# One hybrid layer step: attention, spatial gating, feed-forward, prompt and sample rows

A Trainium2 kernel in Tile, and a series of changes to it. Each change is traced through the code, then its result is given.

The kernel projects prompt and sample rows through `w_in`, forms a layer-normed spatial gate and attention outputs, and ends with an output projection and a gated feed-forward. Matrices are split into high and low float32r halves, so TensorE adds products of halves in PSUM while ScalarE, VectorE and GpSimd scale, split, normalise and gate. Almost all of the first part is written as events, `at(step, phase, fn, ...)`, which are ordered by step, then by phase, then by the order of registration. Tiles of one tag share `bufs` slots, and a tile holds its slot from its first write until its last accessor; semaphores between engines are generated from these accesses. The `g` rows go through `layer_norm`, `gate_split`, `gates`, `gates_u` and `gated`, four token tiles to a group.

## The inputs

The reference program's inputs, by name, type and shape:

~~~text
x_prompt: float32 [1, 2048, 1024]
x_sample: float32 [8, 4, 1024]
cache_k_win: float32 [1, 8, 2048, 8, 64]
cache_v_win: float32 [1, 8, 2048, 8, 64]
norm1_g: float32 [1, 1024]
w_in: float32 [1, 1024, 2560]
sgu_ln_g: float32 [1, 512]
sgu_ln_b: float32 [1, 512]
sgu_w: float32 [1, 8, 128, 128]
sgu_b: float32 [1, 8, 128]
w_out: float32 [1, 1024, 1024]
norm2_g: float32 [1, 1024]
w_gate: float32 [1, 1024, 2816]
w_up: float32 [1, 1024, 2816]
w_down: float32 [1, 2816, 1024]
rel_bias: float32 [32, 8]
final_g: float32 [1024]
~~~

## The kernel

This version passes the check below. Parts that the changes do not touch are left out, as marked.

~~~python
import math
from contextlib import ExitStack
import numpy as np
import concourse.bass as bass
import concourse.tile as tile
from concourse import mybir
from concourse._compat import with_exitstack
from concourse.masks import make_identity
F32 = mybir.dt.float32
F32R = mybir.dt.float32r
AF = mybir.ActivationFunctionType
OP = mybir.AluOpType
AX = mybir.AxisListType
ET = mybir.EngineType
PSUM = bass.MemoryType.PSUM
DRAM = bass.MemoryType.DRAM
P = 128
T = 2048
NT = T // P
D = 1024
KD = D // P
H = 8
C = 64
DA = 512
FF = 2816
NF = FF // P
SB = 8
ST = 4
SR = SB * ST
WB = 2048
EPS = 1e-6
BIG = 3.0e38
SL = 352
def dap(t, offset, pattern):
    return bass.AP(tensor=t.tensor, offset=t.offset + offset, ap=pattern)
class Plan:
    PHASES = ("early", "exp", "low", "scores", "turn", "mid", "values", "out", "misc", "store")
    def __init__(self):
        self.events = []
        self.n = 0
    def at(self, step, phase, fn, *args):
        self.events.append((step, self.PHASES.index(phase), self.n, fn, args))
        self.n += 1
# ... lines 44 to 49 left out
def hymba_step(ctx: ExitStack, tc: tile.TileContext, A: dict, O: dict):
    nc = tc.nc
    sync, act, dve, pool, pe = nc.sync, nc.scalar, nc.vector, nc.gpsimd, nc.tensor
    consts = ctx.enter_context(tc.tile_pool(name="consts", bufs=1))
    psum = ctx.enter_context(tc.tile_pool(name="psum", bufs=2, space=PSUM))
    dram = ctx.enter_context(tc.tile_pool(name="dram", bufs=1, space=DRAM))
    left, low, right = ExitStack(), ExitStack(), ExitStack()
    pairs = ExitStack()
    psum_s = pairs.enter_context(tc.tile_pool(name="psum_s", bufs=2, space=PSUM))
    turn = [0, 0, 0, 0]
    pool_ = {}
    ring = [0, 1]
    def ps_s():
        return psum_s.tile([P, 2, 512], F32, name="ps_s", tag="s", bufs=2)
    def bank(which):
        return psum.tile([P, 512], F32, name="ps_%s%d" % ("ttoo"[which], which), tag="b%d" % which, bufs=1)
    def ps_m(which=None):
        if which is None:
            turn[3] = which = (turn[3] + 1) % 4
        return pool_["pm"].tile([P, 512], F32, name="ps_m%d" % which, tag="m%d" % which, bufs=1)
    def ps_o():
        turn[1] ^= 1
        return bank(2 + turn[1])
    def ps_t(which=None):
        if which is None:
            turn[0] = (turn[0] + 1) % len(ring)
            which = ring[turn[0]]
        return bank(which)
    def ps_a():
        turn[2] = (turn[2] + 1) % 3
        return bank(turn[2])
    qk_d = dram.tile([2, 2, DA, T], F32, name="qk_d")
    v_d = dram.tile([T, DA], F32, name="v_d")
    cat_d = dram.tile([D, T], F32, name="cat_d")
    CP = 4
    f_d = dram.tile([H, 8, CP, 512], F32, name="f_d")
    l12_d = dram.tile([H, 768], F32, name="l12_d")
    l3_d = dram.tile([H, 256], F32, name="l3_d")
    b_d = dram.tile([H, P, 768], F32, name="b_d")
    cs_d = dram.tile([SR, D], F32, name="cs_d")
    zs_d = dram.tile([3, SR, DA], F32, name="zs_d")
    ab_d = dram.tile([NF, 7, P, 512], F32, name="ab_d")
    ident = consts.tile([P, P], F32, name="ident")
    make_identity(nc, ident)
    g1c = consts.tile([P, KD], F32, name="g1c")
    g2c = consts.tile([P, KD], F32, name="g2c")
    rstd = consts.tile([P, NT], F32, name="rstd")
    rstdn = consts.tile([P, NT], F32, name="rstdn")
    def small(tag, width, bufs, rows=P):
        return consts.tile([P, width], F32, name=tag, tag=tag, bufs=bufs)[:rows]
# ... lines 100 to 124 left out
    rp = right.enter_context(tc.tile_pool(name="rp", bufs=1, side="right"))
    def zn_tile():
        return rp.tile([P, 512], F32, name="zn", tag="zn", bufs=3)
    def pair_tile(dtype=F32R):
        return rp.tile([P, 2, 512], dtype, name="pair", tag="pair", bufs=2)
    def wide_tile(name):
        return rp.tile([P, 4, 512], F32R, name=name, tag="wide", bufs=2)
    def raw_tile():
        return rp.tile([P, 512], F32, name="raw", tag="raw", bufs=RAW)
    RAW = 3
    xp = left.enter_context(tc.tile_pool(name="xp", bufs=8))
    wp = left.enter_context(tc.tile_pool(name="wp", bufs=8))
    gate_stack = ExitStack()
    gp = gate_stack.enter_context(tc.tile_pool(name="gp", bufs=1, side="right"))
    sp = left.enter_context(tc.tile_pool(name="sp", bufs=1))
    def big_raw():
        return gp.tile([P, KD, P], F32, name="xr", tag="xr", bufs=2)
    def quad_tile():
        return gp.tile([P, 4, DA], F32, name="un", tag="un", bufs=2)
    xT = {}
    def x_load(t):
        xT[t, "r"] = r = big_raw()
        sync.dma_start(r, A["x_promptT"][:, t * P:(t + 1) * P].rearrange("(k p) t -> p k t", p=P))
    def x_split(t, eng_lo=None):
        xh = xp.tile([P, KD, P], F32R, name="xh", tag="xh")
        xl = xp.tile([P, KD, P], F32R, name="xl", tag="xl")
        split_sb(xh, xl, xT.pop((t, "r")), eng_lo=eng_lo)
        xT[t] = (xh, xl)
    ORDER = ("qkugv", "ugqkv")
    COL = {"q": 0, "k": DA, "v": 2 * DA, "u": 3 * DA, "g": 4 * DA}
    W = {}
    def w_load(n):
        half, ki, k = n // (5 * KD), n // KD % 5, n % KD
        c0 = COL[ORDER[half][ki]]
        W[n, "r"] = r = raw_tile()
        sync.dma_start(r, A["w_in"][k * P:(k + 1) * P, c0:c0 + 512])
    def w_high(n):
        k = n % KD
        wh = wp.tile([P, 512], F32R, name="wh", tag="wh")
        act.activation(wh, W[n, "r"], AF.Copy, scale=g1c[:, k:k + 1])
        W[n] = (wh, None)
    def w_low(n):
        r, k, wh = W.pop((n, "r")), n % KD, W[n][0]
        wl = wp.tile([P, 512], F32R, name="wl", tag="wl")
        dve.scalar_tensor_tensor(wl, r, g1c[:, k:k + 1], wh.bitcast(F32), op0=OP.mult, op1=OP.subtract)
        W[n] = (wh, wl)
    def w_split(n):
        w_high(n)
        w_low(n)
    ss = gp.tile([P, NT], F32, name="ss")
    xn = {}
    def norm1_load(t):
        xn[t] = quad_tile()[:, 0:2]
        sync.dma_start(xn[t], A["x_prompt"][t * P:(t + 1) * P, :].rearrange("p (a b) -> p a b", a=2))
    def norm1_square(t):
        x = xn.pop(t)
        act.activation(x, x, AF.Square, accum_out=ss[:, t:t + 1])
    def norm1_scale(a, b):
        rstd_of(rstd[:, a:b], ss[:, a:b], D, P, b - a)
        dve.tensor_scalar(rstdn[:, a:b], rstd[:, a:b], -0.125, None, op0=OP.mult)
    wg_h = gp.tile([P, H, P], F32R, name="wg_h")
    wg_l = gp.tile([P, H, P], F32R, name="wg_l")
    sgb = gp.tile([P, H], F32, name="sgb")
    lng = gp.tile([P, DA], F32, name="lng")
    lnb = gp.tile([P, DA], F32, name="lnb")
    wbd = gp.tile([SR, H, SR], F32, name="wbd")
    sgbs = gp.tile([SR, H], F32, name="sgbs")
    cms = gp.tile([SR, SR], F32, name="cms")
    mask = {}
    def gate_loads():
        mask["w"] = big_raw()
        sync.dma_start(mask["w"], A["sgu_wT"])
# ... lines 197 to 201 left out
        dve.memset(wbd, 0.0)
        sync.dma_start(sgbs, dap(A["sgu_bT"], 0, [[0, SB], [H, ST], [1, H]]))
        sync.dma_start(cms, A["causal_s"])
    def gate_diagonal(b):
        sync.dma_start(wbd[b * ST:(b + 1) * ST, :, b * ST:(b + 1) * ST], A["sgu_wT"][0:ST, :, 0:ST])
    def gate_masks():
        dve.tensor_mul(mask["w"], mask["w"], mask["c"].unsqueeze(1).broadcast_to([P, H, P]))
        split_sb(wg_h, wg_l, mask["w"])
        dve.tensor_mul(wbd, wbd, cms.unsqueeze(1).broadcast_to([SR, H, SR]))
    xs = consts.tile([P, KD, 2 * SR], F32R, name="xs", tag="cats").rearrange("p k (a b) -> p k a b", a=2)
    rstds = gp.tile([2 * SR, 2], F32, name="rstds")
    sss = gp.tile([2 * SR, 1], F32, name="sss")
    vns = gp.tile([SR, DA], F32, name="vns")
# ... lines 215 to 226 left out
    GROUPS = ((0, 1, 2), (3, 4, 5), (6, 7))
# ... lines 228 to 249 left out
    def scaled(key, ps, t):
        zn[key, t] = z = zn_tile()
        act.activation(z, ps, AF.Copy, scale=(rstdn if key == "q" else rstd)[:, t:t + 1])
    def scaled_g(ps, t):
        zn["g", t] = ps
        act.activation(ps, ps, AF.Copy, scale=rstd[:, t:t + 1])
    def gate_tile(t):
        zn["g", t] = z = zn_tile()
        return z
# ... lines 259 to 268 left out
    def store_transposed(which, t):
        thl = zn.pop((which, t)).rearrange("p z (a t) -> p z a t", a=4)
        for z in range(2):
            sync.dma_start(qk_d[which, z, :, t * P:(t + 1) * P].rearrange("(a p) t -> p a t", p=P), thl[:, z].bitcast(F32))
    def store_rows(key, t):
        sync.dma_start(O[key + "p"][t * P:(t + 1) * P, :], zn[key, t])
    def store_values(t):
        sync.dma_start(v_d[t * P:(t + 1) * P], zn["v", t])
# ... lines 277 to 284 left out
    def layer_norm_b(rows, v):
        r = small("ln_r", 1, 3, rows)
        act.activation(r, v, AF.Sqrt)
        return r
    def layer_norm_c(dst, src, rows, mv, v, r):
        newton(r, v)
        dve.scalar_tensor_tensor(dst, src, mv[:, 0:1], lng[:rows], op0=OP.subtract, op1=OP.mult)
    def layer_norm_d(src, rows, r):
        act.activation(src, src, AF.Copy, scale=r)
        pool.tensor_add(src, src, lnb[:rows])
    def layer_norm(e, key, src, rows, dst=None):
        d = {}
        at(e, "turn", lambda: d.update(src=src(), mv=layer_norm_a(src(), rows)))
        at(e + 1, "early", lambda: d.update(r=layer_norm_b(rows, d["mv"][1])))
        at(e + 1, "turn", lambda: layer_norm_c(dst() if dst else src(), d["src"], rows, *d["mv"], d["r"]))
        at(e + 2, "early", lambda: layer_norm_d(src(), rows, d["r"]))
    def gate_split(t):
        if t % 4 == 0:
# ... lines 303 to 305 left out
    def scaled_u(ps, t):
        if t % 4 == 0:
            un[t // 4] = quad_tile()
        act.activation(un[t // 4][:, t % 4], ps, AF.Copy, scale=rstd[:, t:t + 1])
# ... lines 310 to 324 left out
    def gated(g, ct):
        pt = zn["so", g, ct] = ps_t()
        for n in range(4):
            pe.transpose(pt[:, n * P:(n + 1) * P], un[g][:, n, ct * P:(ct + 1) * P], ident)
    def gated_copy(g, ct):
        pt = zn["so", g, ct]
        zn["so", g, ct] = so = gp.tile([P, 512], F32, name="so", tag="so", bufs=2)
        act.activation(so, pt, AF.Copy)
    def store_gated(g, ct):
        sync.dma_start(cat_d[ct * P:(ct + 1) * P, g * 512:(g + 1) * 512], zn.pop(("so", g, ct)))
# ... lines 335 to 346 left out
    def sample_store(kind):
        z = zn["s", kind]
        sync.dma_start(zs_d["qkv".index(kind)], z)
        if kind != "q":
            sync.dma_start(dap(O[kind + "s"], (WB - ST) * DA, [[WB * DA, SB], [DA, ST], [1, DA]]), z)
    def sample_gate():
        z = zn["s", "g"]
# ... lines 354 to 362 left out
    rb = gp.tile([33, H], F32, name="rb")
    bias_s = gp.tile([P, 3, 1, ST * H], F32, name="bias_s")
    tb = {}
    def table_loads():
        dve.memset(rb, 1.0)
        sync.dma_start(rb[0:32, :], A["rel_bias"])
        tb["12"] = big_raw().rearrange("p a b -> p (a b)")
        sync.dma_start(tb["12"][0:33, 0:768], A["oh12"])
        sync.dma_start(tb["12"][0:33, 768:1024], A["oh3"])
    def table(c0, n, dst):
        pt = ps_t()
        pe.matmul(pt[0:H, 0:n], rb, tb["12"][0:33, c0:c0 + n], start=True, stop=True)
        l_ = zn_tile()[0:H, 0:n]
        act.activation(l_, pt[0:H, 0:n], AF.Copy, scale=-1.0)
        sync.dma_start(dst, l_)
    def table_spread():
        sync.dma_start(b_d[:, :, 0:640], dap(l12_d, 127, [[768, H], [-1, P], [1, 640]]))
        sync.dma_start(b_d[:, :, 640:768], dap(l3_d, 127, [[256, H], [-1, P], [1, P]]))
    def sample_table_load():
        tb["s"] = [big_raw().rearrange("p (a b) t -> p a b t", a=2)[0:33] for _ in range(2)]
        for a in range(3):
            sync.dma_start(tb["s"][a // 2][:, a % 2], A["ohs"][:, a * ST:(a + 1) * ST, :])
    def sample_table():
        pt = ps_t()
        for a in range(3):
            for t in range(ST):
                i = a * ST + t
                pe.matmul(pt[:, i * H:(i + 1) * H], tb["s"][a // 2][:, a % 2, t, :], rb, start=True, stop=True)
        dve.tensor_copy(bias_s.rearrange("p a b c -> p (a b c)"), pt[:, 0:96])
    NFAR, NMID = 96, 96
    S = sp.tile([P, 3, SB, ST * H], F32, name="S_s")
    sel = sp.tile([P, ST], F32, name="sel")
    unit = {}
    def unit_load(key, src, zi, u, b, t):
        tag, bufs = (("kv", 4), ("kv", 4), ("kn", 2))[u] if zi == 1 else ("kv", 4) if u == 0 else ("qv", 3) if u == 1 and t < 3 else ("pr", 3)
        x = sp.tile([P, DA], F32, name=tag, tag=tag, bufs=bufs)
# ... lines 399 to 410 left out
    def query_load(b, t):
        unit["q", b, t] = q = sp.tile([P, DA], F32, name="qb", tag="qv", bufs=3)
        act.dma_start(q, dap(zs_d, (b * ST + t) * DA, [[0, P], [1, DA]]))
    def key_unit(b, t, u, eng):
        x, n = unit["k", b, 2] if u == 2 else unit.pop(("k", b, t, u))
        q = unit["q", b, t]
        pr = sp.tile([P, DA], F32, name="pr", tag="pr", bufs=3)
        eng.tensor_mul(pr[0:n], x[0:n], q[0:n])
        unit["pr", b, t, u] = (pr, n)
    def key_sum(b, t, u):
        pr, n = unit.pop(("pr", b, t, u))
        dve.reduce_sum(S[0:n, u, b, t * H:(t + 1) * H], pr[0:n].rearrange("p (h c) -> p h c", h=H), axis=AX.X)
    def sample_start():
        dve.memset(S, 0.0)
        sync.dma_start(sel, A["sel"])
    def values_start():
        z = sp.tile([P, DA], F32, name="z", tag="kn", bufs=2)
        unit["z"] = z[:, 0:3 * P].rearrange("p (u t m) -> p u t m", u=3, t=ST)
        dve.memset(z, 0.0)
        unit["hm"] = sp.tile([P, DA], F32, name="hm", tag="kn", bufs=2)
        sync.dma_start(unit["hm"], A["headmask"])
    def sample_bias():
        dve.tensor_add(S, S, bias_s.broadcast_to([P, 3, SB, ST * H]))
    def softmax_a(bg):
        pt = ps_t()
        for u in range(3):
            pe.transpose(pt[:, u * P:(u + 1) * P], S[:, u, bg * 4:bg * 4 + 4, :].rearrange("p b t -> p (b t)"), ident)
        nm = small("nm", 3, 2)
        pp = S[:, :, bg * 4:bg * 4 + 4, :].rearrange("p u b t -> p u (b t)")
        dve.tensor_reduce(nm[:, 0:1], pt[:, 0:3 * P], axis=AX.X, op=OP.max)
        dve.tensor_scalar(nm[:, 1:2], nm[:, 0:1], -1.0, None, op0=OP.mult)
        unit["p", bg] = (pp, nm, pt)
    def softmax_e(bg):
        pp, nm, pt = unit["p", bg]
        act.activation(pp, pt[:, 0:3 * P].rearrange("p (u t) -> p u t", u=3), AF.Exp, bias=nm[:, 1:2], accum_out=nm[:, 2:3])
    def softmax_b(bg):
        pp, nm, _ = unit["p", bg]
        dve.reciprocal(nm[:, 2:3], nm[:, 2:3])
        dve.tensor_scalar(pp, pp, nm[:, 2:3], None, op0=OP.mult)
    def softmax_c(bg):
        pp, _, _ = unit.pop(("p", bg))
        pt = ps_t()
        for u in range(3):
            pe.transpose(pt[:, u * P:(u + 1) * P], pp[:, u], ident)
        unit["pT", bg] = pT = sp.tile([P, 3, 4, ST, H], F32, name="pT", tag="pT", bufs=1)
        act.activation(pT.rearrange("p u b t h -> p (u b t h)"), pt[:, 0:3 * P], AF.Copy)
    def probabilities(b):
        dve.tensor_copy(unit["z"][:, :, :, 0:H], unit["pT", b // 4][:, :, b % 4])
# ... lines 459 to 464 left out
    def sample_out_a():
        unit["om"] = om = sp.tile([P, DA], F32, name="om", tag="pr", bufs=3)
        dve.tensor_mul(om, unit["po"], unit["hm"])
    def sample_out_b():
        unit["pa"] = pa = ps_t()
        pe.matmul(pa[0:ST, :], sel, unit["om"], start=True, stop=True)
    def sample_out_c(b):
        unit["ao"] = ao = zn_tile()[0:ST]
        act.activation(ao, unit["pa"][0:ST, :], AF.Copy)
        sync.dma_start(cs_d[b * ST:(b + 1) * ST, 0:DA], unit["ao"])
    sync.dma_start(g1c, A["norm1_c"])
    sync.dma_start(g2c, A["norm2_c"])
    def x_half(t, z):
        xT[t, z] = r = sp.tile([P, DA], F32, name="kv", tag="kv", bufs=4).rearrange("p (k t) -> p k t", k=4)
        if z == 0:
            xT[t] = (xp.tile([P, KD, P], F32R, name="xh", tag="xh"), xp.tile([P, KD, P], F32R, name="xl", tag="xl"))
        sync.dma_start(r, A["x_promptT"][z * 512:(z + 1) * 512, t * P:(t + 1) * P].rearrange("(k p) t -> p k t", p=P))
    def x_half_split(t, z):
        ks = slice(z * 4, z * 4 + 4)
        xh, xl = xT[t]
        split_sb(xh[:, ks], xl[:, ks], xT.pop((t, z)), eng_lo=pool if t else dve)
    B0 = 240
    w_first = [wide_tile("w0"), wide_tile("w1")]
    first = [("w", 0), ("x", 0, 0), ("w", 1), ("w", 2), ("w", 3), ("x", 1, 0), ("x", 2, 0), ("w", 4), ("x", 0, 1), ("w", 5), ("x", 1, 1),
             ("w", 6), ("x", 2, 1), ("w", 7)]
    act.activation(small("rs_v", 1, 4), ident[:, 0:1], AF.Copy)
    for n in range(len(first) + 4):
        if n >= 4:
            (w_split if first[n - 4][0] == "w" else x_half_split)(*first[n - 4][1:])
        if n < len(first):
            if first[n][0] == "w":
                k = first[n][1]
                W[k, "r"] = w_first[k // 4][:, k % 4].bitcast(F32)
                sync.dma_start(W[k, "r"], A["w_in"][k * P:(k + 1) * P, 0:512])
            else:
                x_half(*first[n][1:])
    for n in range(KD, 2 * 5 * KD):
        need = n // KD * 24 + n % KD
        at(need - 9, "misc", w_load, n)
        at(need - 6, "early", w_high, n)
        at(need - 6, "mid", w_low, n)
    for t, s0, s1 in ((3, -1, 1), (4, 0, 2), (5, 2, 5), (6, 6, 10), (7, 8, 13)):
        at(s0, "misc", x_load, t)
        at(s1, "out", x_split, t, pool if t > 4 else dve)
    for j in range(8):
        s0 = 105 + 4 * j if j < 3 else 117 + 3 * (j - 3) if j < 6 else 127 + 3 * (j - 6)
        at(s0 - 3, "misc", x_load, 8 + j)
        at(s0 + 2, "out", x_split, 8 + j, dve if j % 2 else pool)
    n1 = [(0, 3), (1, 4), (3, 6), (4, 11), (7, 12), (11, 14), (14, 17), (16, 19)] + [(18 + 3 * i, 22 + 3 * i) for i in range(8)]
    for t, (a, b) in enumerate(n1):
        at(a, "misc", norm1_load, t)
        at(b, "misc", norm1_square, t)
    for s0, a, b in ((7, 0, 3), (15, 3, 6), (21, 6, 8), (46, 8, 16)):
        at(s0, "early", norm1_scale, a, b)
    at(12, "misc", sample_load)
    at(15, "out", sample_split)
    at(42, "misc", gate_loads)
    for b in range(SB):
        at(44 + b, "misc", gate_diagonal, b)
    at(54, "out", gate_masks)
    at(56, "misc", table_loads)
    at(60, "turn", table, 0, 512, l12_d[:, 0:512])
    at(61, "turn", table, 512, 256, l12_d[:, 512:768])
    at(62, "turn", table, 768, 256, l3_d)
    at(63, "misc", sample_table_load)
    at(65, "misc", table_spread)
    at(70, "turn", sample_table)
    V0 = 168
    for s0, r in ((V0 - 1, [0]), (170, [0, 3]), (B0, [0, 1])):
        at(s0, "early", lambda r=r: ring.__setitem__(slice(None), r))
    for half in range(2):
        for ki, kind in enumerate(ORDER[half]):
            for gi, tiles in enumerate(GROUPS):
# ... lines 538 to 549 left out
                for j, tj in enumerate(tiles):
                    t = half * 8 + tj
                    e, ph = e0 + 2 * j, "out"
                    if last:
                        e, ph = e0, "early"
                    elif third:
                        e, ph = (e0 + 2 * j + 2, "out") if j < 2 else (e0, "early")
                    ps = lambda key=key, j=j: outs[key][j]
                    if kind == "u":
# ... lines 559 to 564 left out
                    if kind in "qk":
                        which = "qk".index(kind)
                        at(e + 1, "turn", transposed, which, kind, t)
                        if kind == "k":
                            at(e + 1, "store", store_rows, kind, t)
                        at(e + 2, "early", transposed_split, which, t)
                        at(e + 2, "store", store_transposed, which, t)
                    elif kind == "v":
                        at(e + 1, "store", store_values, t)
                        at(e + 1, "store", store_rows, kind, t)
                    else:
                        layer_norm(e + 1, t, lambda t=t: zn["g", t], P, lambda t=t: gate_tile(t))
                        f = e + 4 + (3 if tj in (4, 5) else 0)
                        at(f, "turn", gate_split, t)
                        if tj % 4 == 3:
                            g = t // 4
                            for x in range(4):
                                at(f + 2 + x, "turn", gates, g, x)
                                at(f + 3 + x, "early", gates_u, g, x)
                            for x in range(4):
                                at(f + 6 + x, "turn", gated, g, x)
                                at(f + 7 + x, "early", gated_copy, g, x)
                                at(f + 7 + x, "store", store_gated, g, x)
                if half == 0 and gi == 2:
# ... lines 589 to 591 left out
                    elif kind == "g":
                        layer_norm(e0 + 7, "s", lambda: zn["s", "g"], SR)
                        at(e0 + 14, "turn", sample_gate)
    at(30, "misc", sample_start)
    EARLY = 3
    key_runs = [[(b, t, u) for u in (1, 2)] for b in range(EARLY) for t in range(ST)]
    key_runs += [[(b, t, u) for u in range(3 if b >= EARLY else 1)] for b in range(SB) for t in range(ST)]
    i = 0
    for run in key_runs:
        for j, (b, t, u) in enumerate(run):
            s0 = 36 + i if i < 8 * EARLY else 60 + int((i - 8 * EARLY) * 4 / 3)
            if j == 0:
                if t == 0 and run[-1][2] == 2:
                    at(s0 - 2, "misc", unit_load, ("k", b, 2), A["cache_k"], 1, 2, b, 0)
                at(s0 - 2, "misc", query_load, b, t)
            if u < 2:
                at(s0 - 3, "misc", unit_load, ("k", b, t, u), A["cache_k"], 1, u, b, t)
            at(s0, "out", key_unit, b, t, u, pool if u == 1 or u == 2 and b >= EARLY else dve)
            at(s0 + 1, "out", key_sum, b, t, u)
            i += 1
    at(159, "early", sample_bias)
    at(159, "out", values_start)
    for bg in range(2):
        s0 = V0 - 8 + bg * 32
        at(s0, "turn", softmax_a, bg)
        at(s0 + 1, "early", softmax_e, bg)
        at(s0 + 3, "early", softmax_b, bg)
        at(s0 + 5, "turn", softmax_c, bg)
    for b in range(SB):
        s0 = V0 + 8 * b
        at(s0, "early", probabilities, b)
        for i, (u, t) in enumerate([(u, t) for u in range(2) for t in range(ST)] + [(2, 0)]):
            at(s0 + i - 6 + (i > 3), "misc", unit_load, ("v", b, u, t), A["cache_v"], 2, u, b, t)
        for u in range(3):
            at(s0 + 1 + 2 * u, "out", value_round, b, u)
        at(s0 + 6, "early", sample_out_a)
        at(s0 + 8, "turn", sample_out_b)
        at(s0 + 9, "early", sample_out_c, b)
    plan.run(190)
    gate_stack.close()
    ro = right.enter_context(tc.tile_pool(name="ro", bufs=1, side="right", reuse_waits="tile"))
    hev_stack = ExitStack()
    hev = hev_stack.enter_context(tc.tile_pool(name="hev", bufs=1, side="right", reuse_waits="tile"))
    def hsmall(tag, width, bufs, rows=P):
        return ro.tile([P, width], F32, name=tag, tag=tag, bufs=bufs)[:rows]
    def row_tile(name):
        return ro.tile([P, D], F32, name=name, tag="row", bufs=2)
    heads, loads, sts, fs, obs, o3s, spare = {}, {}, {}, {}, {}, {}, {}
    def value_tile(n):
        if n % 4 == 1:
            return hev.tile([P, NT, 2, C], F32, name="ve", tag="v", bufs=1)
        return hv.tile([P, NT, 2, C], F32, name="v", tag="v", bufs=3)
# ... lines 644 to 649 left out
    def load_head(h):
        d = heads[h] = {}
        qk = hev if h % 2 == 0 else hod
        for nm, w_, parts in (("qh", 0, (0, 0)), ("k", 1, (0, 1)), ("ql", 0, (1, 1))):
            t_ = d[nm] = qk.tile([P, T], F32R, name=nm, tag="qk", bufs=3)
# ... lines 655 to 677 left out
    def band_scores(it):
        d, st, n = it["d"], it["st"], it["n"]
        k0 = max(0, n - 4)
        nk = n + 1 - k0
        w = nk * P
# ... lines 683 to 693 left out
    def band_bias(it):
        d, st, n, s, c0, w = (it[x] for x in ("d", "st", "n", "s", "c0", "w"))
        it["e"] = e = ap_.tile([P, 640], F32, name="e", tag="e", bufs=3)
        dve.tensor_tensor_reduce(e[:, 0:w], s[:, c0:c0 + w], d["b12"][:, 640 - w:640], 1.0, BIG,
                                 OP.add, OP.min, st[:, 0, n:n + 1])
    def band_exp(it):
        e, st, n, w = it["e"], it["st"], it["n"], it["w"]
        act.activation(e[:, 0:w], e[:, 0:w], AF.Exp, bias=st[:, 0, n:n + 1], scale=-1.0,
                       accum_out=st[:, 1, n:n + 1])
    def band_turn(it):
        n, e, k0, nk, grp = it["n"], it["e"], it["k0"], it["nk"], it["grp"]
        G, j = n // 4, n % 4
        if j == 0:
            grp["p"] = ap_.tile([P, 20, P], F32, name="pt", tag="pt", bufs=2)
# ... lines 708 to 722 left out
    def low_parts(it):
        for dst, p in it["lo"]:
            dve.tensor_copy(dst, p)
    def band_values(it, part):
# ... lines 727 to 732 left out
        L = max(len(s) for s in seqs)
        for x in range(part * L // 2, (part + 1) * L // 2):
            for z, seq in enumerate(seqs):
                if x >= len(seq):
                    continue
                i = seq[x]
                j0, j1 = max(2 * z, i - 4), min(2 * z + 1, i)
                pe.matmul(o[z * C:(z + 1) * C, (j0 - 2 * z) * P:(j1 - 2 * z + 1) * P].rearrange("p (a b) -> p a b", b=P),
                          d["vb"][:, 4 * G - 4 + i, d["z"], :],
                          grp["p"][:, 16 - 4 * i + 5 * j0:16 - 4 * i + 5 * j1 + 1:5, :], start=(x == 0), stop=(x == len(seq) - 1))
    def band_out(it):
        G, h = it["n"] // 4, it["h"]
        if G == 0:
            t_ = lo.tile([P, T], F32, name="ob", tag="ob", bufs=2)
            obs[h], spare["ob", h] = t_[:, 0:1024], t_[:, 1024:T]
        act.activation(obs[h][:, G * 256:(G + 1) * 256], it["grp"]["o"][:, 0:256], AF.Copy)
    def strided_order(h, r4):
        d = heads[h]
        d["sq", r4] = t_ = ap_.tile([P, 3, 4, P], F32R, name="sq", tag="sq", bufs=2)
# ... lines 752 to 760 left out
    def strided_bias(it):
        d, st, r4, s = it["d"], it["st"], it["n"], it["s"]
        it["e"] = e = ap_.tile([P, 4, P], F32, name="e3", tag="e3", bufs=2)
        dve.tensor_tensor(e, s.rearrange("p (a b) -> p a b", a=4), d["b3"].unsqueeze(1).broadcast_to([P, 4, P]), op=OP.add)
        m = st[:, 2, r4 * 4:r4 * 4 + 4]
        dve.tensor_reduce(m, e, axis=AX.X, op=OP.min)
    def strided_sub(it):
        st, r4, e = it["st"], it["n"], it["e"]
        m = st[:, 2, r4 * 4:r4 * 4 + 4]
        pool.tensor_sub(e, e, m.unsqueeze(2).broadcast_to([P, 4, P]))
    def strided_exp(it):
        act.activation(it["e"], it["e"], AF.Exp, scale=-1.0)
    def strided_sum(it):
        st, r4 = it["st"], it["n"]
        dve.reduce_sum(st[:, 3, r4 * 4:r4 * 4 + 4], it["e"], axis=AX.X)
    def strided_turn(it):
# ... lines 777 to 779 left out
        it["eT"] = ap_.tile([P, 512], F32, name="eT", tag="eT", bufs=2)
# ... lines 781 to 793 left out
    def strided_out(it):
        r4, h = it["n"], it["h"]
        if r4 == 0:
            t_ = rp.tile([P, T], F32, name="o3", tag="wide", bufs=2)
# ... lines 798 to 800 left out
    class Stats:
        def __init__(self, h, st, r0=0, r1=P, eng=pool):
            self.h, self.st, self.r0, self.r1, self.eng = h, st, r0, r1, eng
        def small(self, tag, n):
            return hsmall(tag, n * NT, 2)[0:self.r1].rearrange("p (a t) -> p a t", a=n)
        def a(self):
            n = self.r1 // 8
            self.m = ap_.tile([P, 2 * P], F32, name="sm", tag="sm", bufs=1).rearrange("p (a n g) -> p a n g", a=2, g=8)[:, :, 0:n]
            self.eng.tensor_tensor(self.m, self.st["t"][:, 0:2, 0:n].unsqueeze(3).broadcast_to([P, 2, n, 8]),
                              sel_g.unsqueeze(1).unsqueeze(1).broadcast_to([P, 2, n, 8]), op=OP.mult)
        def b(self):
            self.p = pt = ps_a()
# ... lines 813 to 822 left out
        def weights_e(self):
            act.activation(self.f[:, 0:2, :], self.f[:, 0:2, :], AF.Exp)
        def weights_b(self):
# ... lines 826 to 830 left out
            dve.reciprocal(m, m)
            dve.tensor_mul(f[:, 0:2, :], f[:, 0:2, :], m.unsqueeze(1).broadcast_to([self.r1, 2, NT]))
        def store(self):
            n = self.r1 - self.r0
# ... lines 835 to 838 left out
    def merge_load(h, ch):
# ... lines 840 to 842 left out
        else:
            t_ = raw_tile(), zn_tile()
        for c in range(2):
            sync.dma_start(t_[c], dap(f_d, (h * 8 + 2 * (ch + c)) * CP * 512, [[512, 2 * CP], [0, C // CP], [1, 512]]))
# ... lines 847 to 864 left out
    cats = consts.tile([P, KD, 2 * SR], F32R, name="cats", tag="cats")
    def sgu_sample_cat_load():
        sgu["c"] = pair_tile(F32)[0:SR]
        sync.dma_start(sgu["c"].rearrange("p a b -> p (a b)"), cs_d)
# ... lines 869 to 877 left out
    def begin(h):
        loads[h] = load_head(h)
        sts[h] = dict(t=hsmall("st", 4 * NT, 3).rearrange("p (a t) -> p a t", a=4))
    def load(h):
        next(loads[h])
    def finish_load(h):
        for _ in loads[h]:
            pass
    def scores(it):
        it.update(d=heads[it["h"]], st=sts[it["h"]]["t"])
        (strided_scores if it["kind"] == "s" else band_scores)(it)
    def bias(it):
        (strided_bias if it["kind"] == "s" else band_bias)(it)
    FIRST = list(range(8)) + ["s", 8, 9, "s", 10, 11, "s", 12, "s", 13, 14, 15]
    OTHER = [0, 1, "s", 2, 3, 4, 5, "s", 6, 7, 8, 9, "s", 10, 11, 12, 13, "s", 14, 15]
    LAST = [0, "s", 1, "s", 2, "s", 3, "s", 4, 5, 6, 7] + list(range(8, NT))
# ... lines 894 to 910 left out
    NI = len(OTHER)
    L = B0 + len(items) - 1
    at(222, "misc", begin, 0)
    for y in (222, 224, 226, 228):
        at(y, "misc", load, 0)
    at(232, "misc", load, 0)
    at(B0 + 3, "early", load, 0)
    at(B0 + 3, "store", load, 0)
    for h in range(1, H):
        s0 = B0 + (h - 1) * NI
        at(s0 + 1, "misc", begin, h)
        for y in (1, 2, 3, 4) if h % 2 else (1, 2, 3, 4, 10, 12):
            at(s0 + y, "misc", load, h)
        if h % 2:
            at(s0 + 5, "misc", finish_load, h)
    def stats_of(h, steps, r0, r1):
        d = {}
# ... lines 928 to 930 left out
    for h in range(H):
# ... lines 932 to 934 left out
        if end:
            x = s0 - NI
            stats_of(h, [(x + y, ph) for y, ph in ((14, "early"), (14, "turn"), (15, "early"), (16, "early"), (16, "early"), (16, "mid"))], 0, 64)
            steps = ((2, "early"), (2, "turn"), (3, "early"), (4, "early"), (5, "early"), (5, "early"))
            at(x + 18, "mid", merge_load, h, 0)
            for part in range(3):
# ... lines 941 to 943 left out
        else:
            steps = ((2, "misc"), (3, "misc"), (4, "early"), (5, "early"), (5, "misc"), (6, "mid"))
            for ch, (a, b) in enumerate(((8, 11), (8, 14), (11, 17), (11, 24) if ahead else (11, 20))):
                if ch % 2 == 0:
# ... lines 948 to 956 left out
    for i, it in enumerate(items):
# ... lines 958 to 960 left out
        if it["kind"] == "s":
            at(x - 3, "out", strided_order, h, n)
            at(x + 2, "early", strided_sub, it)
            at(x + 3, "exp", strided_exp, it)
            at(x + 4, "mid", strided_sum, it)
            at(x + 4, "turn", strided_turn, it)
            if "grp" in it:
                g = it["grp"]
                at(g["x"] + 4, "mid", strided_values, it)
                at(g["x"] + 7, "early", strided_out, it)
                continue
            v = min(y for y in range(x + 6, x + 14) if y not in taken)
            taken.add(v)
            at(v, "values", strided_values, it)
            at(v + 1, "early", strided_out, it)
            continue
        at(x + 2, "exp", band_exp, it)
        at(x + 3, "turn", band_turn, it)
        at(x + 4, "low", low_parts, it)
        if n % 4 == 3:
            for part in range(2):
                at(x + it["grp"]["y"][part], "values", band_values, it, part)
            at(x + it["grp"]["y"][2], "early", band_out, it)
    at(B0 + 19, "misc", sgu_sample_cat_load)
    at(B0 + 22, "scores", sgu_sample_cat)
    plan.run(B0)
    left.close()
    lo = low.enter_context(tc.tile_pool(name="lo", bufs=1, reuse_waits="tile"))
    hod = left.enter_context(tc.tile_pool(name="hod", bufs=1, reuse_waits="tile"))
    hv = left.enter_context(tc.tile_pool(name="hv", bufs=1, reuse_waits="tile"))
    ap_ = left.enter_context(tc.tile_pool(name="attn", bufs=2, reuse_waits="tile"))
    sel_g = ap_.tile([P, 8], F32, name="sel_g", bufs=1)
    sel_r = ap_.tile([P, NT], F32, name="sel_r", bufs=1)
    dve.reduce_sum(sel_g, ident.rearrange("p (g r) -> p g r", g=8), axis=AX.X)
    dve.reduce_sum(sel_r, ident.rearrange("p (g r) -> p r g", g=8), axis=AX.X)
    FC = 2
    TOK = (0, 4, 1, 3, 5, 2, 6)
    def fraw():
        return pool_["fw"].tile([P, 512], F32, name="fr", tag="fr", bufs=8)
    def op_tile():
        t_ = pool_["fg"].tile([P, 2, 512], F32R, name="op", tag="op", bufs=8)
        return t_[:, 0], t_[:, 1]
    def wide_pair(name):
        t_ = rp.tile([P, 2, 1024], F32R, name=name, tag="wide", bufs=2)
        return t_[:, 0], t_[:, 1]
    def ob_pair(name):
        t_ = lo.tile([P, 2, 1024], F32R, name=name, tag="ob", bufs=2)
        return t_[:, 0], t_[:, 1]
    def square_tile():
        return pair_tile(F32).rearrange("p a b -> p (a b)")
    pieces = [(src, dst, b, q) for src, dst in (("cache_k", "ks"), ("cache_v", "vs")) for b in range(SB) for q in range(8)]
    def roll(n):
        for src, dst, b, q in pieces[:n]:
# ... lines 1014 to 1018 left out
    def later(n, fn, *args):
        due[clock[0] + n, len(seq)] = (fn, args)
        seq.append(0)
# ... lines 1022 to 1026 left out
    class Block:
# ... lines 1028 to 1033 left out
        def place(self):
            self.X = []
            for nm in ("xh2", "xl2"):
                t_ = fc.tile([P, 6 * 28 * 64], F32R, name=nm, tag=nm)
                self.X.append(t_[:, 0:self.nt * 28 * self.w].rearrange("p (i n) -> p i n", i=self.nt))
            self.ops = [x.rearrange("p i (j k w) -> p i j k w", j=7, k=4) for x in self.X]
    def acc_tile(B, i):
        if i not in B.acc:
            B.acc[i] = fc.tile([P, D], F32, name="acc%d" % i, tag="acc%d" % i)[0:P if B.rows[i] == P else 2 * SR]
        return B.acc[i]
# ... lines 1044 to 1052 left out
    def load_wo(half, s, staged):
        raws["o", half, s] = w_ = staged()
        r0 = (s + 4) % KD * P
        sync.dma_start(w_, A["w_out"][r0:r0 + P, half * 512:(half + 1) * 512])
    def split_wo(B, half, s, place, eng_lo=None):
        B.wo[half, s] = wh, wl = place(s)
        split_sb(wh, wl, raws.pop(("o", half, s)), eng_lo=eng_lo)
    half1 = {}
    def half1_place(s):
        if s % 2 == 0:
            half1[s // 2] = wide_pair("woh") if s % 4 == 0 else ob_pair("wol")
        return tuple(x[:, s % 2 * 512:(s % 2 + 1) * 512] for x in half1[s // 2])
    def place_of(B, i):
        return tuple(x[:, i, 0:KD * P].rearrange("p (s t) -> p s t", t=P) for x in B.X)
# ... lines 1067 to 1074 left out
    HOME = {1: ("ob", H - 2), 2: ("o3", H - 2), 3: ("o3", H - 1), 4: ("ob", H - 1)}
# ... lines 1076 to 1089 left out
    def split_cat(B, i):
        ch, cl, a, b = B.late.pop(i)
        act.activation(ch[:, a:b], cl[:, a:b].bitcast(F32), AF.Copy)
        dve.tensor_sub(cl[:, a:b], cl[:, a:b].bitcast(F32), ch[:, a:b].bitcast(F32))
# ... lines 1094 to 1120 left out
    def rms_c(s1, n):
        v, r = s1[:n, 1:2], s1[:n, 2:3]
        newton(r, v)
        return r
    def norm2_half(B, i):
        B.s1[i] = s1 = fl.tile([P, 4], F32, name="s1", tag="s1", bufs=6)
        act.activation(zn_tile(), B.acc[i][:, 0:512], AF.Square, accum_out=s1[:, 0:1])
    def norm2_a(B, i, put_off):
# ... lines 1129 to 1133 left out
        else:
            s1 = fl.tile([P, 4], F32, name="s1", tag="s1", bufs=6)
            if n != P:
                B.xns = fc.tile([P, D], F32, name="xns", tag="acc5")
# ... lines 1138 to 1183 left out
    POOL_LOW = (2, 4, 5)
    def load_source(f, j):
        ab.setdefault(f, {})[j] = w_ = fraw()
        sync.dma_start(w_, ab_d[f, j])
# ... lines 1188 to 1200 left out
    def sums(f, j):
        d, eng = ab[f], pool if f else dve
        if j == 4:
            d["t"] = (raw_tile(), raw_tile()) if f == 0 else (lambda t_: (t_[:, 0], t_[:, 1]))(pair_tile(F32))
            d[4] = d["t"][0]
            eng.tensor_sub(d[4], d[0], d["q", 1])
# ... lines 1207 to 1215 left out
    def keep(f, j):
        sync.dma_start(ab_d[f, j], ab[f][j])
    def high(f, j):
        ops[f, j] = op_tile()
        act.activation(ops[f, j][0], ab[f][j], AF.Copy)
    def low_half(f, j):
        hi, lo_ = ops[f, j]
        (pool if f or j in POOL_LOW else dve).tensor_sub(lo_, ab[f][j], hi.bitcast(F32))
    def both_halves(f, j):
        high(f, j)
        low_half(f, j)
    FIRST_STAGES = (((gained, 0), (gained, 1)), ((gained, 2), (gained, 3), (sums, 4), (high, 0)),
# ... lines 1228 to 1230 left out
    ODD_STAGES = (((sums, 4), (sums, 3), (keep, 0)), ((sums, 1), (both_halves, 0), (keep, 6), (keep, 2)), ((both_halves, 1), (keep, 4)),
                  ((both_halves, 2), (keep, 3)), ((both_halves, 3), (keep, 1)), ((sums, 5), (both_halves, 4)), ((both_halves, 5),),
                  ((both_halves, 6), (keep, 5)), ())
    EVEN_STAGES = (((both_halves, 0), (keep, 3)), ((both_halves, 1), (keep, 1)), ((both_halves, 2),), ((both_halves, 3),),
                   ((sums, 5), (both_halves, 4)), ((both_halves, 5),), ((both_halves, 6), (keep, 5)), (), ())
    ODD_AHEAD = {5: ((gained, 0), (gained, 1)), 6: ((gained, 2), (gained, 3))}
    EVEN_AHEAD = {3: ((gained, 0), (gained, 1)), 4: ((gained, 2), (gained, 3), (keep, 0)), 5: ((sums, 4), (sums, 3), (keep, 6)),
# ... lines 1238 to 1248 left out
    def ahead_of(f, s):
        for fn, j in (ODD_AHEAD if f % 2 else EVEN_AHEAD).get(s, ()):
            fn(f, j)
    def load_down(f):
        raws["d", f] = w_ = pool_["fd"]
        sync.dma_start(w_, A["w_down"][f * P:(f + 1) * P, :])
    wd = {}
    def split_down(f):
        wd[f % FC] = ob_pair("dw")
        split_sb(*wd[f % FC], raws.pop(("d", f)))
    def product(B, u, q):
# ... lines 1260 to 1265 left out
        for k in range(4):
# ... lines 1267 to 1269 left out
            pe.matmul(out, wl[:, ks], xh[:, :, k], start=False, stop=(k == 3))
        rings = ((raw_tile, raw_tile, raw_tile, zn_tile), (zn_tile, zn_tile, zn_tile, raw_tile), (zn_tile, raw_tile, zn_tile, raw_tile))[min(u["n"], 2)]
        if q in (0, 1, 3, 4):
            v = (0, 1, None, 2, 3)[q]
# ... lines 1274 to 1302 left out
    def silu_of(u, z, c):
        g = bank(z)[:, 0:c.shape[-1]] if u["f"] else c
        act.activation(g, c, AF.Silu)
        return g
# ... lines 1307 to 1351 left out
    def final_a(B, i, then=None):
# ... lines 1353 to 1357 left out
        s1 = fl.tile([P, 4], F32, name="s1", tag="s1", bufs=6)
# ... lines 1359 to 1376 left out
    B = blocks[0]
# ... lines 1378 to 1380 left out
    def last_head_free():
        hev_stack.close()
        pool_["fg"] = right.enter_context(tc.tile_pool(name="fg", bufs=8, side="right", reuse_waits="tile"))
    def first_place():
        return tuple(pair_tile().rearrange("p a b -> p (a b)").rearrange("p (s t) -> p s t", s=KD) for _ in range(2))
    def open_bank(B, i):
        n = B.banks[i]
        return bank(n) if n < 2 else ps_m(n - 2)
    def open_part(B, i, ss, start, stop):
        if start:
            B.open[i] = open_bank(B, i)
        out_part(B, i, 0, ss, B.open[i], start, stop)
    def open_end(B, i):
        out_end(B, i, 0, B.open.pop(i))
    stage = {}
    def first_stage(s):
        if s == 0:
            stage["w"] = value_tile(H).rearrange("p n z c -> p (n z c)")
        return stage["w"][:, s % 4 * 512:(s % 4 + 1) * 512]
    at(L - 13, "early", last_head_free)
    for s, (a, b) in enumerate(((-12, -9), (-12, -9), (-12, -8), (-12, -7), (-8, -5), (-8, -4), (-7, -3), (-6, -2))):
        at(L + a, "misc", lambda s=s: load_wo(0, s, lambda: first_stage(s)))
        at(L + b, "misc", split_wo, B, 0, s, lambda s: op_tile())
    at(L - 3, "misc", lambda: load_cat(B, 0, 0, 7, first_place()))
# ... lines 1405 to 1412 left out
    pool_["pm"] = ctx.enter_context(tc.tile_pool(name="psum_m", bufs=1, space=PSUM, reuse_waits="tile"))
    plan.run(U0)
    left.close()
    fc = left.enter_context(tc.tile_pool(name="fc", bufs=1, reuse_waits="tile"))
    pool_["fw"] = left.enter_context(tc.tile_pool(name="fw", bufs=1, reuse_waits="tile"))
    fl = right.enter_context(tc.tile_pool(name="fl", bufs=1, side="right", reuse_waits="tile"))
# ... lines 1419 to 1421 left out
    def acc_place(i):
        return tuple(fc.tile([P, D], F32R, name="accm", tag="acc%d" % (i + z)).rearrange("p (s t) -> p s t", t=P) for z in range(2))
    def both(*what):
        for fn, *args in what:
            fn(*args)
    def half1_split(B, *ss):
        for s in ss:
            split_wo(B, 1, s, half1_place)
    def half1_load(*ss):
        for s in ss:
            load_wo(1, s, fraw)
# ... lines 1433 to 1445 left out
    def open_unit(B, i):
        for c in range(2):
            tick()
            open_part(B, i, range(c * 4, c * 4 + 4), c == 0, c == 1)
# ... lines 1450 to 1455 left out
    def second_end(B, i, ps, put_off=2):
        out_end(B, i, 1, ps)
        norm2_a(B, i, put_off)
# ... lines 1459 to 1501 left out
    def first_end(B, i):
        open_end(B, i)
        if B.rows[i] == P:
            norm2_half(B, i)
# ... lines 1506 to 1546 left out
    for bi, B in enumerate(blocks):
# ... lines 1548 to 1551 left out
        if B.last:
            hs4 = consts.tile([P, 4, 2 * SR], F32R, name="hs4", tag="cats")
# ... lines 1554 to 1592 left out
        def downs_of(pair, a, b):
            for i in rows[a:b]:
                down_unit(B, i, pair)
# ... lines 1596 to 1660 left out
_OUT = {"yp": (T, D), "ys": (SR, D), "kp": (T, DA), "vp": (T, DA), "ks": (SB, WB, DA), "vs": (SB, WB, DA),
# ... lines 1662 to 1687 left out
def kernel(**inputs):
# ... lines 1689 to 1692 left out
    for name, a in _arrays(inputs).items():
        arrays[f"in_{name}_dram"] = a
        A[name] = nc.dram_tensor(f"in_{name}_dram", a.shape, mybir.dt.from_np(a.dtype), kind="ExternalInput").ap()
    for name, shape in _OUT.items():
        O[name] = nc.dram_tensor(f"out_{name}_dram", shape, F32, kind="ExternalOutput").ap()
# ... lines 1698 to 1705 left out
~~~

## The check

Each version is built for the chip and then run in the instruction-level simulator with its race detector on. The run must end, and the outputs must be finite and agree with the reference within bounds. A version can fail by a data race (a PSUM bank conflict among them), a semaphore race, a deadlock, NaN or inf, wrong values, a read of memory that it has not written, or a refusal by the build. The simulator fills memory that was never written with NaN and refuses most reads of bytes that still belong to an earlier tile. Tile gives a tile its slot at its first write; tiles of one tag take their slots in the order in which the code first writes them, while other ready work may be reordered; a deadlock over slots is found when the kernel is built.

## Change 1, to the kernel above

~~~diff
--- before.py
+++ after.py
@@ -574,7 +574,7 @@
                         at(e + 1, "store", store_rows, kind, t)
                     else:
                         layer_norm(e + 1, t, lambda t=t: zn["g", t], P, lambda t=t: gate_tile(t))
-                        f = e + 4 + (3 if tj in (4, 5) else 0)
+                        f = e + 4 + ((3 if half else 5) if tj in (4, 5) else 0)
                         at(f, "turn", gate_split, t)
                         if tj % 4 == 3:
                             g = t // 4
~~~

The change plans `gate_split` for tiles 4 and 5 of the first half two steps later and leaves the second half as it was. Two things are to be checked: whether the three `zn` slots that `gate_tile` shares are released in time for the next `zn_tile` writes, and whether `gate_split(4)` still falls between the first group's last `gates` and the second group's first.

The tag `zn` has three slots. Let E be tile 3's `e`; tiles 4, 5, 6 and 7 have E+2, E+4, E+8 and E+10, since a group takes `KD` = 8 steps. `layer_norm_c` opens `gate_tile(t)` at `e`+2, which is E+4, E+6, E+10 and E+12. The splits that read these tiles stand at E+11, E+13, E+12 and E+14. At E+10 tiles 4, 5 and 6 fill the three slots, tile 3's having been read at E+4. Tile 7 asks at E+12, one step after `gate_split(4)`, so a slot is free for it.

Tile 3 sets `f` to E+4, and `gates(0, x)` stand at E+6 to E+9. `gate_split(4)` at E+11 opens the new `wide` pair behind all four readers and ahead of the other splits of its group. Tile 7 sets `f` to E+14, so `gates(1, 0)` stands at E+16, behind all four splits. In the second half the expression still gives 3, so groups 2 and 3 keep their steps.

Verdict: it passes the check.

Result: the version passed the check.

## Change 2, to the kernel above

~~~diff
--- before.py
+++ after.py
@@ -156,7 +156,7 @@
     def w_load(n):
         half, ki, k = n // (5 * KD), n // KD % 5, n % KD
         c0 = COL[ORDER[half][ki]]
-        W[n, "r"] = r = raw_tile()
+        W[n, "r"] = r = w_first[k // 4][:, k % 4].bitcast(F32) if n < 4 * KD else raw_tile()
         sync.dma_start(r, A["w_in"][k * P:(k + 1) * P, c0:c0 + 512])
     def w_high(n):
         k = n % KD
~~~

The change makes `w_load` place weights with `n < 4 * KD` in slices of the two `w_first` tiles instead of a `raw_tile`. Two things are to be checked: whether each `w_first` slice has been read by `w_high` and `w_low` before `w_load` of `n + KD` rewrites it, and whether both `wide` slots stay with `w_first` until the last of these weights is read.

`w_first` is two tiles of four slices, so its eight slices match `k` = 0 to 7. Slice `k` is first read by `w_split(k)` in the loop over `first`, which the code runs ahead of the plan. Then `need - 9` puts `w_load` at 15+k, 39+k and 63+k, and `need - 6` puts `w_high` and `w_low` at 18+k, 42+k and 66+k. Each later rewrite follows the last read of its slice by 21 steps, and each read follows its load by three. The results go to `wh` and `wl` in `wp`, so nothing reads the slice afterwards.

Tag `wide` has `bufs=2`, and a slot is released only after every accessor of its tile. The last accessor is `w_low(31)` at step 73. The next pair in `wide` is the one `gate_split(0)` opens. Its input needs the `g` weights, n = 24 to 31, whose `need` runs to step 79, and then a layer norm before `f = e + 4`. Both slots are free by then. From n = 32, at step 87, loads use `raw_tile` again.

Verdict: it passes the check.

Result: the version passed the check.

## Change 3, to the kernel above

~~~diff
--- before.py
+++ after.py
@@ -500,7 +500,7 @@
                 x_half(*first[n][1:])
     for n in range(KD, 2 * 5 * KD):
         need = n // KD * 24 + n % KD
-        at(need - 9, "misc", w_load, n)
+        at(max(need - 29 + 2 * (n % KD), 6 + 2 * (n % KD)) if n < 4 * KD else need - 9, "misc", w_load, n)
         at(need - 6, "early", w_high, n)
         at(need - 6, "mid", w_low, n)
     for t, s0, s1 in ((3, -1, 1), (4, 0, 2), (5, 2, 5), (6, 6, 10), (7, 8, 13)):
~~~

The change plans `w_load` for `n < 4 * KD` earlier, two or three steps apart within a block, and leaves `w_high` and `w_low` where they were. Two things are to be checked: whether the three `raw` slots can be released in the order in which the loads now claim them, and whether `sync` transfers behind a waiting `w_load` are not needed for that release.

`raw_tile` has `bufs=RAW`, and `RAW = 3`. For n = 8+k the new expression gives step 6+2k, so `w_load(8)`, `w_load(9)` and `w_load(10)` take the three slots at steps 6, 8 and 10. `w_load(11)` asks for a fourth at step 12. The first slot comes back only after `w_high(8)` and `w_low(8)`, which stay at `need - 6` = 18. The fourth load therefore needs work planned six steps behind it.

All these loads are issued on `sync`. The Trainium skill's "DMA: Bandwidth & Descriptors" says that a DMA's wait is made on the issuing sequencer, and the kernel's `tc.manual_schedule` keeps the instructions of SP in the order written, so later transfers on `sync` stand behind `w_load(11)`. One of them is `norm1_load(6)`, planned at 14 by the pair `(14, 17)`. Its reader `norm1_square(6)` runs on `act` at step 17 and cannot start. `tc.manual_schedule` keeps ScalarE's instructions in the order written too, so `w_high(8)` at 18 stays behind it. The circle is closed: `w_load(11)` waits for `w_high(8)`, that for `norm1_square(6)`, that for `norm1_load(6)`, and that for `w_load(11)`.

Verdict: it deadlocks.

Result: the version deadlocked.

~~~text
DeadlockException: Deadlock detected!
Tile raw_385 (needed by I-386, InstDMACopy from kernel.py::160) is waiting for a slot of tag 'raw' (without tag= or offset=, a tile's tag is its name) of pool 'rp' (bufs=3); all of that tag's slots are held by raw_288, raw_324, raw_352.
If the tiles on a line above must be live at the same time, raise bufs= for their tag or give some of them another tag.
  line 1698, in kernel: with tile.TileContext(nc) as tc:
~~~
